# A change to a kernel

A Trainium2 kernel in Tile. Each change is traced through the code before it is run; then its result is given, and at the end why.

## The inputs

From the reference program:

~~~python
D_MODEL = 1024
BATCH = 1
SEQ = 256
DEPTH = 1
HEAD_DIM = 64
NSA_HEADS = 8
NSA_KV_HEADS = 2
NSA_GROUP = NSA_HEADS // NSA_KV_HEADS
SB_HEADS = 8
CMP_BLOCK = 32
CMP_STRIDE = 16
CMP_HIDDEN = HEAD_DIM
SEL_BLOCK = 64
SEL_TOPK = 16
WINDOW = 512
NSA_QBLOCK = 64
SB_QBLOCK = 128
N_BUCKETS = 32
MAX_DISTANCE = 128
D_FF = 4 * D_MODEL
EPS = 1e-6
FORCED_BONUS = 1e4
NEG_BLOCK = -1e9
NEG_LOGIT = -1e30
Q_A_W = NSA_HEADS * HEAD_DIM
KV_A_W = NSA_KV_HEADS * HEAD_DIM
GATE_A_W = NSA_HEADS * 3
SB_W = SB_HEADS * HEAD_DIM
IN_SPLITS = (Q_A_W, KV_A_W, KV_A_W, KV_A_W, KV_A_W, KV_A_W, KV_A_W, GATE_A_W, SB_W, SB_W, SB_W, D_MODEL, D_MODEL)
IN_WIDTH = Q_A_W + 6 * KV_A_W + GATE_A_W + 3 * SB_W + 2 * D_MODEL
MEM_LEN = 256
CHUNK = 128
SG_GROUPS = 8
SG_GROUP_DIM = 64
SG_WIDTH = SG_GROUPS * SG_GROUP_DIM
MLA_HEADS = 8
MLA_NOPE = 64
MLA_ROPE = 32
MLA_V = 64
MLA_QK = MLA_NOPE + MLA_ROPE
MLA_Q_RANK = 384
MLA_KV_RANK = 256
MLA_WIDTH = MLA_HEADS * MLA_V
MEM_HEADS = 4
COL_U = 0
def setup_inputs(seed=0):
    out = dict(first_inputs(seed))
    for name, value in second_inputs(seed + 1).items():
        if name != "x":
            out[name + "_2"] = value
    return out
def setup_inputs(seed=0):
    import zlib
    import numpy as np
    out = dict(_drawn_inputs(seed))
    spreads = {}
    factors = {'rel_bias': 3.27,
     'norm1_g': 8.0,
     'norm2_g': 5.325,
     'cmp_k_w1': 3.374,
     'cmp_k_w2': 3.211,
     'q_norm_g': 8.0,
     'k_norm_g': 8.0,
     'ffn1_norm_2': 2.901,
     'mix_norm_2': 2.846,
     'b_gate_2': 21.573,
     'sg_ln_g_2': 39.058,
     'sg_ln_b_2': 64.0,
     'mla_cq_norm_2': 8.0,
     'mla_ckv_norm_2': 8.0,
     'mla_q_norm_2': 8.0,
     'mla_k_norm_2': 8.0,
     'mem_norm_2': 8.0,
     'mem_q_norm_2': 8.0,
     'mem_k_norm_2': 8.0,
     'ffn2_norm_2': 10.623,
     'sg_b_2': 6.536}
    for name, (base, spread) in spreads.items():
        noise = np.random.default_rng([zlib.crc32(name.encode()), seed]).standard_normal(out[name].shape)
        drawn = base * np.exp(spread * noise) if base else spread * noise
        out[name] = __import__('jax').numpy.asarray(drawn.astype(out[name].dtype))
    for name, factor in factors.items():
        out[name] = (out[name] * factor).astype(out[name].dtype)
    return out
~~~

## The kernel

This version passes the check below. Parts that the changes do not touch are left out, as marked.

~~~python
import math
from contextlib import ExitStack
import numpy as np
import concourse.bass as bass
import concourse.tile as tile
from concourse import mybir
F32 = mybir.dt.float32
F32R = mybir.dt.float32r
I32 = mybir.dt.int32
AF = mybir.ActivationFunctionType
OP = mybir.AluOpType
AX = mybir.AxisListType
P = 128
T = 256
D = 1024
KD = 8
# ... lines 17 to 27 left out
def _plan():
# ... lines 29 to 46 left out
    ma = vb + 512
    mb = ma + D
# ... lines 49 to 51 left out
        for nm, c0, c1 in (("z1a", kv0, kv0 + 512), ("z1b", kv0 + 512, g0 + 24), ("z1c", q0, 512)):
# ... lines 53 to 59 left out
    for nm, c in (("qb", qb), ("kb", kb)):
# ... lines 61 to 68 left out
        for nm, c in (("ma", ma), ("mb", mb)):
# ... lines 70 to 104 left out
    for nm, c in (("u2", cu), ("qm", cq)):
# ... lines 106 to 176 left out
        out.append(np.ascontiguousarray(np.concatenate([c[n] for n in names], axis=1)))
# ... lines 178 to 196 left out
def _pack(a):
# ... lines 198 to 228 left out
    w1 = np.stack([a["cmp_k_w1"].reshape(16, P, 64), a["cmp_v_w1"].reshape(16, P, 64)])
    w1 = np.ascontiguousarray(w1.transpose(2, 0, 1, 3))
# ... lines 231 to 305 left out
        hi = self.hi_pool.tile([P, 1024], F32R, tag="whi", name=f"ph{self.seq}")
        lo = self.lo_pool.tile([P, 1024], F32R, tag="wlo", name=f"pl{self.seq}")
        self.nc.scalar.activation(hi, t, AF.Copy)
        self.nc.gpsimd.tensor_tensor(lo, t, hi.bitcast(F32), op=OP.subtract)
# ... lines 310 to 323 left out
    def fill(self, la=4, most=3):
# ... lines 325 to 346 left out
def _model(es, tc, nc, x_in, mem_in, wst, sm_in, rows_in, w1_in, cw2_in, sgw_in, posi_in, cst_in, cst1_in, oh_in, out, dbg):
    ACT, DVE, PE, POOL = nc.scalar, nc.vector, nc.tensor, nc.gpsimd
# ... lines 349 to 354 left out
    xp = es.enter_context(tc.tile_pool(name="xT", bufs=2))
# ... lines 356 to 367 left out
    def rot(*tags):
        turn[tags] = turn.get(tags, -1) + 1
        return ps(tags[turn[tags] % len(tags)])
# ... lines 371 to 373 left out
    def wbank():
        return rot("w0", "w1")
    def tbank():
        return rot("t0", "t1")
    def debug(name, ap):
        if name in dbg:
            nc.gpsimd.dma_start(dbg[name], ap)
    def mm(o, l, r, start, stop):
        PE.matmul(o, l, r, start=start, stop=stop, skip_group_check=True)
# ... lines 383 to 409 left out
    def ada(label, raw):
        nm, sec, k = label
# ... lines 412 to 431 left out
        DVE.scalar_tensor_tensor(accs[sec], raw, c, accs[sec], op0=OP.mult, op1=OP.add)
# ... lines 433 to 440 left out
    for n, (f0, f1) in enumerate(PARTS):
# ... lines 442 to 457 left out
        nc.gpsimd.dma_start(t, bass.AP(tensor=rows_in.tensor, offset=rows_in.offset + o + off, ap=[[0, P], [1, t.shape[1]]]))
# ... lines 459 to 467 left out
    def split_bank(bank, hi, lo, view=None):
        src = bank if view is None else view(bank)
        ACT.activation(hi, src, AF.Copy)
        DVE.tensor_tensor(lo, src, hi.bitcast(F32), op=OP.subtract)
    class Norm:
# ... lines 473 to 477 left out
        def square(self, h):
            j = sc.tile([P, 512], F32, tag="junk", name="junk", bufs=1)
# ... lines 480 to 482 left out
        def gain(self, h):
            sl = slice(h * 512, h * 512 + 512)
            DVE.tensor_tensor(self.xn[h], xr[:, self.t, sl], self.gB[:, sl], op=OP.mult)
        def pre(self):
# ... lines 487 to 490 left out
        def post(self, h):
            t = self.t
            b = tbank()
            for j in range(4):
                mm(b[:, j * P:(j + 1) * P], self.xn[h][:, j * P:(j + 1) * P], self.dg, True, True)
            if self.shC is None:
                hi, lo = (z[:, 4 * h:4 * h + 4, t * P:(t + 1) * P] for z in self.Y)
                z = b.rearrange("p (f q) -> p f q", f=4)
                ACT.activation(hi, z, AF.Copy)
# ... lines 500 to 502 left out
            for z, c, hi, lo in blocks:
                ACT.activation(hi, z, AF.Identity, bias=c)
            def rest():
# ... lines 506 to 513 stand in the diff
            if t == 1 and mid:
                mid()
            b = banks[t] if banks else lbank()
            for s, lab in enumerate(labels):
                hi, lo = S.use(lab)
                for j, k in enumerate(ks_of[s]):
                    for w in (hi, lo):
                        mm(b[:, :width], XH[:, k, t * P:(t + 1) * P], w[:, j * width:(j + 1) * width], k == 0 and w is hi, False)
                for j, k in enumerate(ks_of[s]):
                    mm(b[:, :width], XL[:, k, t * P:(t + 1) * P], hi[:, j * width:(j + 1) * width], False, k == KD - 1)
# ... lines 524 to 526 left out
                    evac(t, b)
                S.fill()
                if tick:
                    tick(3 * len(ks_of[s]) * width / 2400)
            outs.append(b)
        return outs
    KS2 = [(0, 1), (2, 3), (4, 5), (6, 7)]
    def lin_A(dst, hi, lo, XH, XL, nk=8, w0=0, k0=0, tick=None):
        for k in range(nk):
            sl = slice((w0 + k) * P, (w0 + k + 1) * P)
            mm(dst, hi[:, sl], XH[:, k0 + k, :], k == 0, False)
            mm(dst, hi[:, sl], XL[:, k0 + k, :], False, False)
# ... lines 539 to 544 stand in the diff
            hi, lo = S.use(lab)
            lin_A(b[:, i * 256:i * 256 + 256], hi, lo, XH, XL, tick=bg.tick)
            S.done(lab)
            S.fill()
        return b
    class Background:
        def __init__(self):
            self.now, self.live = 0.0, []
        def add(self, *gens):
            for g in gens:
                self.live.append([self.now, g])
# ... lines 556 to 562 left out
        def tick(self, cost):
# ... lines 564 to 576 left out
    bg = Background()
# ... lines 578 to 584 left out
    ACT.activation(sc_c, S_("c"), AF.Silu)
# ... lines 586 to 589 left out
    mm(b[:8, :384], tb[:33], oh, True, True)
    brow = sp.tile([8, 384], F32, name="brow")
    ACT.activation(brow, b[:8, :384], AF.Copy)
# ... lines 593 to 598 left out
    for t in range(2):
        ACT.activation(xn1[:, t], xr[:, t], AF.Copy, scale=rx[:, t:t + 1])
    xnT = sp.tile([P, 8, T], F32, name="xnT")
    def x_transposes(h):
        for t in range(2):
            b = tbank()
            transpose4(xn1[:, t], 4 * h, b)
            ACT.activation(xnT[:, 4 * h:4 * h + 4, t * P:(t + 1) * P], b.rearrange("p (f q) -> p f q", f=4), AF.Copy)
# ... lines 607 to 610 left out
        nc.sync.dma_start(NB, bass.AP(tensor=d.tensor, offset=d.offset + 1, ap=[[1, P], [384, 8], [1, 256]]))
    S.hooks[S.chunk_of(("qb", 0)) + 3] = skew
    onesr = per.tile([P, 1], F32R, name="onesr")
    ACT.activation(onesr, C("ones"), AF.Copy)
    def column_sum(parts, h):
        b = wbank()
        for i in range(2):
            mm(b, onesr.to_broadcast([P, P]), parts[i][:, h * 512:h * 512 + 512], i == 0, i == 1)
        return b
    cols = sp.tile([P, 2, 8], F32, name="cols")
    XH, XL = new_xT("u1")
    flat = xn1.rearrange("p a b -> p (a b)")
    uf = [flat[:, f * T:f * T + T] for f in (0, 1, 4, 5, 2, 3, 6, 7)]
    zw = {"z1a": 512, "z1b": 280, "z1c": 512}
    zb = {"z1a": (ps("a3"), ps("a2")), "z1b": (ps("w0"), ps("w1")), "z1c": (ps("a0"), ps("a1"))}
    def first_norm(n):
        f0, f1 = PARTS[n]
        w = f1 - f0
# ... lines 629 to 641 left out
        for i in range(2):
            for f in range(f0, f1):
                o = (i * w + f - f0) * P
                for j, a in enumerate(sums):
                    mm(cb[:, i * w + f - f0:i * w + f - f0 + 1], a[:, o:o + P], C("ones"), j == 0, j == len(sums) - 1)
# ... lines 647 to 651 left out
        for f in range(f0, f1):
            ACT.activation(XH[:, f], xnT[:, f], AF.Identity, scale=cols[:, 1, f:f + 1], bias=cols[:, 0, f:f + 1])
            (POOL if f - f0 > 1 else DVE).tensor_scalar(uf[f], xnT[:, f], cols[:, 1, f:f + 1], cols[:, 0, f:f + 1], op0=OP.mult, op1=OP.add)
        for f in range(f0, f1):
            DVE.tensor_tensor(XL[:, f], uf[f], XH[:, f].bitcast(F32), op=OP.subtract)
    def first_products(n, nm, evac):
        f0, f1 = PARTS[n]
        w = zw[nm]
        for i in range(f0 // 2, f1 // 2):
            hi, lo = S.use((nm, i))
            for t in range(2):
                for j in range(2):
                    k = 2 * i + j
                    mm3(zb[nm][t][:, :w], XH[:, k, t * P:(t + 1) * P], XL[:, k, t * P:(t + 1) * P],
                        hi[:, j * w:(j + 1) * w], lo[:, j * w:(j + 1) * w], k == 0, k == KD - 1)
                if k == KD - 1:
                    evac(t, zb[nm][t])
            S.done((nm, i))
# ... lines 670 to 672 left out
    for n in range(len(PARTS) - 1):
        for nm in zw:
            if nm == "z1c":
                first_norm(n + 1)
            first_products(n, nm, None)
# ... lines 678 to 681 left out
    mp = mixA.enter_context(tc.tile_pool(name="mix1", bufs=1))
    prepA = ExitStack()
    pp = prepA.enter_context(tc.tile_pool(name="prep1", bufs=1, side="right"))
    WK = mixA.enter_context(tc.tile_pool(name="mix1w", bufs=1))
    cw2 = mp.tile([64, 2, 64], F32, name="cw2")
# ... lines 687 to 690 left out
    VS = mp.tile([P, 2, 256], F32, name="VS")
    QT = mp.tile([P, 4, T], F32, name="QT")
    KT = mp.tile([P, 2, 2, T], F32, name="KT")
    KCT = mp.tile([P, 2, 30], F32, name="KCT")
    POOL.memset(KCT, 0.0)
    VBD = mp.tile([120, 8, 64], F32, name="VBD")
    PCT = mp.tile([120, T], F32, name="PCT")
    GA = mp.tile([P, 2, 24], F32, name="GA")
    QBT = mp.tile([P, 4, T], F32, name="QBT")
    KBT = mp.tile([P, 4, T], F32, name="KBT")
    VB = mp.tile([P, 2, 512], F32, name="VB")
# ... lines 702 to 767 left out
        kb_ = ps("w0")
# ... lines 769 to 779 left out
        b = ps("w1")
# ... lines 781 to 805 left out
        DVE.tensor_reduce(mn, e, axis=AX.X, op=OP.min)
# ... lines 807 to 812 left out
        DVE.tensor_reduce(mn, e, axis=AX.X, op=OP.add)
# ... lines 814 to 828 left out
    def nsa(lane, tag, units):
        yield from wait("exp")
        for h, br in units:
# ... lines 832 to 841 left out
            for t, sl, _ in parts:
                ACT.activation(s[:, sl], s[:, sl], AF.Exp, bias=mn[:, t:t + 1], scale=-1.0, accum_out=su[:, t:t + 1])
# ... lines 844 to 846 left out
            for t, sl, _ in parts:
                DVE.tensor_scalar(s[:, sl], s[:, sl], su[:, t:t + 1], GA[:, t, 3 * h + 1 + br:3 * h + 2 + br], op0=OP.mult, op1=OP.mult)
# ... lines 849 to 853 left out
            ACT.activation(pt, b[:, :384], AF.Copy)
# ... lines 855 to 857 left out
            while g and (nsa_n[0] < 8 or bg.now < nsa_n[2]):
                yield 0.0, 0.4
            if nsa_b[g] is None:
                nsa_b[g] = ps("a3")
                for pair in range(2):
                    mm(nsa_b[g][:, pair * 256:pair * 256 + 256],
# ... lines 864 to 867 left out
            mm(ob, v[0], pt[:, 0:256], False, False)
            mm(ob[:, 128:256], v[1], pt[:, 256:384], False, True)
            nsa_n[g] += 1
            if nsa_n[g] == 8:
                nsa_n[2] = bg.now + 0.75
                split_bank(nsa_b[g], OTH[:, 2 * g:2 * g + 2], OTL[:, 2 * g:2 * g + 2], lambda z: z.rearrange("p (a q) -> p a q", a=2))
# ... lines 874 to 876 left out
        POOL.affine_select(v, v, pattern=[[0, 2], [1, P]], compare_op=OP.is_gt, fill=0.0, base=0, channel_multiplier=-1)
    def stick():
        yield from wait("exp", "kb", "cmp")
        ob = None
        for h in range(8):
            o, pair = 64 * (h % 2), h // 2
            b = ps("t1")
            mm(b[:, 0:256], KBT[o:o + 64, pair, 0:P], QBT[o:o + 64, pair, :], True, False)
            mm(b[:, 256:384], KBT[o:o + 64, pair, P:T], QBT[o:o + 64, pair, P:T], False, False)
# ... lines 886 to 893 left out
            mm(b[:, 0:256], C("negtri"), z[:, 0:256], False, False)
            mm(b[:, 256:384], C("negtri"), z[:, 256:384], False, False)
            mm(b[:, 128:256], C("negones").to_broadcast([P, P]), z[:, 256:384], False, True)
# ... lines 897 to 904 left out
            mm(u, VB[:, 0, h * 64:h * 64 + 64], a[:, 0:256], True, False)
            mm(u[:, 128:256], VB[:, 1, h * 64:h * 64 + 64], a[:, 256:384], False, True)
            if h in (3, 7):
                g = h // 4
                split_bank(ob, OTH[:, 4 + 2 * g:6 + 2 * g], OTL[:, 4 + 2 * g:6 + 2 * g], lambda z: z.rearrange("p (a q) -> p a q", a=2))
            yield 0.64, 0.0
    lin_set[0] = ("a0", "a1")
    for nm, parts in (("z1a", ((ZT, 0, 0, 384), (VS, 0, 384, 128))),
                         ("z1b", ((ZT, 384, 0, 128), (VS, 128, 128, 128), (ZT, 512, 256, 24))),
                         ("z1c", ((ZT, 536, 0, 512),))):
        def evac(t, b):
            for dst, o, i, n in parts:
                ACT.activation(dst[:, t, o:o + n], b[:, i:i + n], AF.Copy)
        first_products(len(PARTS) - 1, nm, evac)
        flags.add(nm)
    bg.add(prep_c(), prep_k())
    bg.tick(0.0)
    debug("zt", ZT.rearrange("p a b -> p (a b)"))
    OTH, OTL = new_xT("ot")
    units = [(2 * g + i, br) for g in range(4) for br in range(2) for i in range(2)]
    bg.add(chain(wait("exp"), cmp_attn()), stick(), *[nsa(i, tg, units[i::3]) for i, tg in enumerate(("w0", "w1", "t0"))])
    for nm, dst, scl in (("qb", QBT, 0.125), ("kb", KBT, 1.0)):
        for m in (0, 2):
            b = lin_A_pair((nm, m), (nm, m + 1), XH, XL)
            ACT.activation(dst[:, m:m + 2], b.rearrange("p (a q) -> p a q", a=2), AF.Copy, scale=scl)
    flags.add("kb")
    lin_B([("vb", i) for i in range(4)], KS2, 512, XH, XL, bg.tick, evac=lambda t, b: ACT.activation(VB[:, t], b, AF.Copy))
    flags.add("vb")
    bg.until(lambda: "cmp" in flags)
    prepA.close()
    sgA = ExitStack()
    sgp = sgA.enter_context(tc.tile_pool(name="sgA", bufs=1, side="right"))
# ... lines 937 to 941 left out
    def ada_row(sec, parts, dst, plus_one_times=None):
        for h in range(2):
            b = column_sum(parts, h)
            if plus_one_times is None:
                ACT.activation(dst[:, h * 512:h * 512 + 512], b, AF.Copy)
            else:
                DVE.scalar_tensor_tensor(dst[:, h * 512:h * 512 + 512], b, 1.0, plus_one_times[:, h * 512:h * 512 + 512],
                                         op0=OP.add, op1=OP.mult)
            bg.tick(0.43)
        S.drop(parts[2])
    parts = None
    for m in range(8):
        if parts:
            ada_row(2, parts, gate1)
            parts = ()
        if S.at > S.index[("ada", 2, 7)] and parts is None:
            parts = S.put(accs[2])
        b = lin_A_pair(("ma", m), ("mb", m), XH, XL)
        ACT.activation(SG[:, m], b.rearrange("p (a q) -> p a q", a=2), AF.Copy)
    S.until(("ada", 4, 7))
    b = wbank()
    for f in range(8):
        mm(b[:, f:f + 1], accs[3][:, f * P:(f + 1) * P], C("ones"), True, True)
    ACT.activation(sh2, b[:, :8], AF.Copy)
# ... lines 966 to 972 stand in the diff
        ACT.activation(XH[:, m], src, AF.Copy)
        DVE.tensor_tensor(XL[:, m], src, XH[:, m].bitcast(F32), op=OP.subtract)
    ACT.activation(SG[:, 0], SG[:, 0], AF.Sigmoid)
    for m in range(8):
        hi, lo = S.use(("up", m))
        if m == 2:
            ada_row(4, parts, g2, g2)
        if m < 7:
            ACT.activation(SG[:, m + 1], SG[:, m + 1], AF.Sigmoid)
        b = lbank()
        lin_A(b[:, 0:256], hi, lo, OTH, OTL, nk=4, w0=0, k0=0)
        lin_A(b[:, 256:512], hi, lo, OTH, OTL, nk=4, w0=4, k0=4)
        S.done(("up", m))
        S.fill()
        g = SG[:, m]
        DVE.tensor_tensor(g, b.rearrange("p (a q) -> p a q", a=2), g, op=OP.mult)
        (POOL if m < 7 else DVE).tensor_tensor(g[:, 0], g[:, 0], g[:, 1], op=OP.add)
# ... lines 990 to 996 stand in the diff
        ACT.preload_act_table_set("sqrt_and_others")
        for h in range(2):
            for t in range(2):
                b = lbank()
                for i in range(4):
                    hi, lo = S.use((nm, h, i))
                    for j in range(2):
                        k = 2 * i + j
                        mm3(b, XH[:, k, t * P:(t + 1) * P], XL[:, k, t * P:(t + 1) * P], hi[:, j * 512:j * 512 + 512],
                            lo[:, j * 512:j * 512 + 512], k == 0, k == 7)
                    if t == 1:
                        S.done((nm, h, i))
# ... lines 1009 to 1016 left out
                if h == 1:
                    nr[t].pre()
# ... lines 1019 to 1023 left out
    def res_gate(gate, room):
        def f(t, h, b):
            sl = slice(h * 512, h * 512 + 512)
            g = room(h)
            DVE.tensor_tensor(g, b, gate[:, sl], op=OP.mult)
            DVE.tensor_tensor(xr[:, t, sl], xr[:, t, sl], g, op=OP.add)
        return f
    def res_scale(s):
        def f(t, h, b):
            sl = slice(h * 512, h * 512 + 512)
            DVE.scalar_tensor_tensor(xr[:, t, sl], b, s, xr[:, t, sl], op0=OP.mult, op1=OP.add)
        return f
    SGf = SG.rearrange("p a b q -> p (a b q)")
    X, post1 = out_proj("wo", XH, XL, res_gate(gate1, lambda h: SGf[:, 2560 + 512 * h:3072 + 512 * h]), g2, sh2, "u2", SGf)
    mixA.close()
    debug("h1", xr.rearrange("p a b -> p (a b)"))
    def down_mm(lab, H, bank, j, n, t, h):
        hi, lo = S.use(lab)
        sl = slice(h * 512, h * 512 + 512)
        mm3(bank, H[0][:, t * P:(t + 1) * P], H[1][:, t * P:(t + 1) * P], hi[:, sl], lo[:, sl], j == 0, j == n - 1)
# ... lines 1044 to 1049 left out
    def down_tail(labs, Hs, banks, n, resid, gB, name, room):
        last = gB is None
        if not last:
            Y = new_xT(name)
# ... lines 1054 to 1056 left out
        def finish(t, h):
# ... lines 1058 to 1063 left out
            if h == 1:
                nr[t].pre()
        for t in range(2):
            for h in range(2):
                for i, (lab, j) in enumerate(labs):
# ... lines 1069 to 1112 left out
        DVE.tensor_scalar(nn, nn, MAGIC, None, op0=OP.subtract)
# ... lines 1114 to 1123 left out
    def mem_kv(half, between, then):
        lin_B([("kvm", half, i) for i in range(4)], KS2, 512, MH, ML, None, between, banks=[wbank(), wbank()],
              evac=lambda t, b: ACT.activation((km, vmem)[half][:, t], b, AF.Copy))
        then()
    def mem_keys():
# ... lines 1129 to 1132 left out
        DVE.tensor_reduce(kss, j.rearrange("p (h d) -> p h d", h=8), axis=AX.X, op=OP.add)
# ... lines 1134 to 1136 left out
        DVE.tensor_tensor(k8, k8, rk[:, :, None].to_broadcast([P, 8, P]), op=OP.mult)
        yield 0.0, 3.0
        for t in range(2):
            b = tbank()
            transpose4(km[:, t], 0, b)
            ACT.activation(kmT[:, :, t * P:(t + 1) * P], b.rearrange("p (f q) -> p f q", f=4), AF.Copy, scale=S_("gkm"))
            yield 0.43, 2.5
    hidA = ExitStack()
    hid = hidA.enter_context(tc.tile_pool(name="hid1", bufs=6))
    f1 = row_bcast("ffn1_norm_2", gp.tile([P, D], F32, tag="g", name="f1"))
# ... lines 1147 to 1156 stand in the diff
        ACT.activation(HH, r2, AF.Copy)
        DVE.tensor_tensor(HL, r2, HH.bitcast(F32), op=OP.subtract)
        for i in range(2):
            Hs[2 * p + i] = (HH[:, i], HL[:, i])
    room = hid.tile([P, 2048 + 256], F32, name="room1", bufs=1)
    hh = [[hid.tile([P, 2, T], F32R, tag=tg, name=f"{tg}{p}") for tg in ("hh", "hl")] for p in range(2)]
    r4 = []
    def head(t, b):
        r = hid.tile([P, 512], F32, tag="r", name=f"rh{t}", bufs=2)
        ACT.activation(r, b, AF.Relu)
        DVE.scalar_tensor_tensor(r, b, 0.0, r, op0=OP.max, op1=OP.mult)
# ... lines 1168 to 1177 stand in the diff
            for t in range(2):
                tb_ = tbank()
                transpose4(r4[t], 0, tb_)
                for q in range(2):
                    split_bank(tb_[:, q * 256:q * 256 + 256].rearrange("p (f q) -> p f q", f=2), hh[q][0][:, :, t * P:(t + 1) * P],
# ... lines 1183 to 1189 stand in the diff
            kvp = kvA.enter_context(tc.tile_pool(name="kv", bufs=1, side="right"))
            kmT = kvp.tile([P, 4, T], F32, name="kmT")
            vmem = kvp.tile([P, 2, 512], F32, name="vmem")
            memA = ExitStack()
            mt = memA.enter_context(tc.tile_pool(name="mem", bufs=1, side="right"))
# ... lines 1195 to 1201 left out
        if p == 4:
            bg.add(mem_norm(), rope_table())
        bg.tick(5.2)
# ... lines 1205 to 1207 left out
        if p == 14:
            for h in range(2):
                b = column_sum(parts, h)
                ACT.activation(gate2[:, h * 512:h * 512 + 512], b, AF.Copy)
            S.drop(parts[2])
        for q in _downs(p):
            for j in (2 * q, 2 * q + 1):
                down_tile(("m2", j), Hs.pop(j), banks, j, NHID1)
                bg.tick(2.6)
    bg.drain()
    X, late, post1 = down_tail([(("m2", j), j) for j in range(NHID1 - 4, NHID1)], Hs, banks, NHID1,
                      res_gate(gate2, lambda h: hid.tile([P, 512], F32, tag="r", name=f"rg{h}", bufs=2)), f1, "x1", room)
    mem_kv(0, late, post1)
    hidA.close()
    block1.close()
    debug("h2", xr.rearrange("p a b -> p (a b)"))
# ... lines 1224 to 1233 stand in the diff
            DVE.tensor_tensor(HL, r, HH.bitcast(F32), op=OP.subtract)
            Hs[j] = (HH, HL)
        room = hid.tile([P, 2048 + 256], F32, name=f"{pre}room", bufs=1) if gB is not None else None
        hh = [[hid.tile([P, T], F32R, tag=tg, name=f"{pre}{tg}{i}") for tg in ("hh", "hl")] for i in range(2)]
        r2 = []
        def first(t, b):
            r = hid.tile([P, T], F32, tag="r", name=f"{pre}rh{t}", bufs=2)
            ACT.activation(r, b[:, :256], AF.Silu)
            DVE.tensor_tensor(r, r, b[:, 256:512], op=OP.mult)
# ... lines 1243 to 1252 stand in the diff
                tb_ = tbank()
                for t in range(2):
                    for i in range(2):
                        PE.transpose(tb_[:, i * T + t * P:i * T + (t + 1) * P], r2[t][:, i * P:(i + 1) * P], ident)
# ... lines 1257 to 1263 stand in the diff
            if j >= TAIL:
                down_tile((pre, "d", j - TAIL), Hs.pop(j - TAIL), banks, j - TAIL, FFT)
                bg.tick(2.6)
        bg.drain()
        return down_tail([((pre, "d", j), j) for j in range(FFT - TAIL, FFT)], Hs, banks, FFT, res_scale(0.5), gB, name, room)
    gp = es.enter_context(tc.tile_pool(name="gb2", bufs=1))
    mixg = row_bcast("mix_norm_2", gp.tile([P, D], F32, tag="g", name="mixg"))
    hidA = ExitStack()
    hid = hidA.enter_context(tc.tile_pool(name="hid2", bufs=7))
    X, late, post1 = swiglu("f1", X, None, mixg, "hmix", mem_keys)
    XH, XL = X
# ... lines 1275 to 1277 left out
    debug("x1", xr.rearrange("p a b -> p (a b)"))
    mixB = ExitStack()
    mp = mixB.enter_context(tc.tile_pool(name="mix2", bufs=1))
    stage1 = ExitStack()
    s1p = stage1.enter_context(tc.tile_pool(name="mix2a", bufs=1, side="right"))
    sgw = s1p.tile([P, 8, P], F32, name="sgw")
    nc.gpsimd.dma_start(sgw, sgw_in)
    POOL.affine_select(sgw, sgw, pattern=[[0, 8], [1, P]], compare_op=OP.is_ge, fill=0.0, base=0, channel_multiplier=-1)
# ... lines 1286 to 1289 left out
    qg = row_bcast("mla_q_norm_2", mp.tile([P, 96], F32, name="qg"))
    kg = row_bcast("mla_k_norm_2", mp.tile([P, 96], F32, name="kg"))
# ... lines 1292 to 1295 left out
    KR = mp.tile([P, 2, 32], F32, name="KR")
    VM = mp.tile([P, 2, 8, 64], F32, name="VM")
    pq = mixB.enter_context(tc.tile_pool(name="mix2q", bufs=1))
# ... lines 1299 to 1304 left out
    for bn in range(2):
        def evac(t, b):
            if bn == 0:
                ACT.activation(ZC[:, t, 0:336], b[:, :336], AF.Copy)
            else:
                ACT.activation(ZC[:, t, 336:640], b[:, :304], AF.Copy)
                ACT.activation(KR[:, t], b[:, 304:336], AF.Copy)
        lin_B([("z2a", bn, k) for k in (0, 3, 6)], [(0, 1, 2), (3, 4, 5), (6, 7)], 336, XH, XL, evac=evac)
    CH = s1p.tile([P, 5, T], F32R, name="CH")
    CL = s1p.tile([P, 5, T], F32R, name="CL")
    sskr = mp.tile([P, 2], F32, name="sskr")
    OT3H = mp.tile([P, 4, T], F32R, name="OT3H")
    OT3L = mp.tile([P, 4, T], F32R, name="OT3L")
    def prep_c():
        ss = s1p.tile([P, 2, 2], F32, name="ssc")
        for t in range(2):
            j = s1p.tile([P, 672], F32, tag="jc", name=f"jc{t}")
            ACT.activation(j[:, :384], ZC[:, t, :384], AF.Square, accum_out=ss[:, 0, t:t + 1], scale=float(384 ** -0.5))
            ACT.activation(j[:, 384:640], ZC[:, t, 384:640], AF.Square, accum_out=ss[:, 1, t:t + 1], scale=float(256 ** -0.5))
            ACT.activation(j[:, 640:672], KR[:, t], AF.Square, accum_out=sskr[:, t:t + 1])
# ... lines 1325 to 1338 left out
    def spatial():
# ... lines 1340 to 1356 left out
        for gg in range(2):
            b = wbank()
            for g in range(4):
                mm(b[:, g * P:(g + 1) * P], sgw[:, 4 * gg + g], VG[:, :, (4 * gg + g) * 64:(4 * gg + g + 1) * 64], True, True)
            ya = YA[:, :, gg * 256:gg * 256 + 256].rearrange("p c (g d) -> p c g d", g=4)
            pv = b.rearrange("p (g c d) -> p c g d", g=4, c=2)
            bb_ = S_("sgb")[:, 4 * gg:4 * gg + 4][:, :, None].to_broadcast([P, 4, 64])
# ... lines 1364 to 1367 left out
        for f2 in range(2):
# ... lines 1369 to 1372 left out
            split_bank(b, OT3H[:, 2 * f2:2 * f2 + 2], OT3L[:, 2 * f2:2 * f2 + 2], lambda z: z.rearrange("p (a q) -> p a q", a=2))
            yield 0.43, 0.75
        flags.add("spatial")
    def prep_m():
        ss = pq.tile([P, 8], F32, name="ssm2")
        for t in range(2):
            j = s1p.tile([P, 672], F32, tag="jc", name=f"jm{t}")[:, :512]
            ACT.activation(j, QM[:, t], AF.Square, scale=float(128 ** -0.5))
            DVE.tensor_reduce(ss[:, 4 * t:4 * t + 4], j.rearrange("p (h d) -> p h d", h=4), axis=AX.X, op=OP.add)
# ... lines 1382 to 1386 left out
        for t in range(2):
            q4 = QM[:, t].rearrange("p (h d) -> p h d", h=4)
            DVE.tensor_tensor(q4, q4, r[:, 4 * t:4 * t + 4][:, :, None].to_broadcast([P, 4, P]), op=OP.mult)
# ... lines 1390 to 1392 left out
            ACT.activation(QMT[:, :, t * P:(t + 1) * P], b.rearrange("p (f q) -> p f q", f=4), AF.Copy, scale=gqm)
# ... lines 1394 to 1396 left out
    bg.add(prep_c())
    lin_set[0] = ("a0", "a1")
    for nm, dst, fn in (("v2", VG, AF.Gelu), ("u2", UG, AF.Gelu), ("qm", QM, AF.Copy)):
        lin_B([(nm, i) for i in range(4)], KS2, 512, XH, XL, bg.tick, evac=lambda t, b: ACT.activation(dst[:, t], b, fn))
        flags.add(nm)
        if nm == "v2":
            bg.add(spatial())
    bg.add(prep_m())
    bg.until(lambda: "prep_c" in flags)
    def small_lin(nm, nk, k0, width, tags):
        bb = [ps(tg) for tg in tags]
        for k in range(nk):
            hi, lo = S.use((nm, k))
            for t in range(2):
                for h in range(2):
                    sl = slice(h * width, (h + 1) * width)
                    mm3(bb[2 * t + h][:, :width], CH[:, k0 + k, t * P:(t + 1) * P], CL[:, k0 + k, t * P:(t + 1) * P], hi[:, sl],
                        lo[:, sl], k == 0, k == nk - 1)
            S.done((nm, k))
            S.fill()
            if tags[0] == "a0":
                bg.tick(12 * width / 2400)
        return bb
    bb = small_lin("uq", 3, 0, 384, ("a0", "a1", "a2", "a3"))
    for i in range(4):
        h = 4 * (i % 2)
        ACT.activation(QL[:, i // 2, h:h + 4].rearrange("p a b -> p (a b)"), bb[i][:, :384], AF.Copy)
    bb = small_lin("ukv", 2, 3, 512, ("w0", "w1", "t0", "t1"))
    for i in range(4):
        h = 4 * (i % 2)
        z = bb[i].rearrange("p (h d) -> p h d", h=4)
        ACT.activation(KN[:, i // 2, h:h + 4, 0:64], z[:, :, 0:64], AF.Copy)
        ACT.activation(VM[:, i // 2, h:h + 4], z[:, :, 64:128], AF.Copy)
    bg.until(lambda: flags.issuperset(("spatial", "jc")))
    stage1.close()
    WK = mixB.enter_context(tc.tile_pool(name="mix2w", bufs=1))
    stage2 = ExitStack()
    s2p = stage2.enter_context(tc.tile_pool(name="mix2b", bufs=1, side="right"))
    XBH, XBL = new_xT("ot3")
    GT = s2p.tile([P, 24, T], F32, name="GT")
    gq2 = s2p.tile([96, 1], F32, name="gq2")
    gk2 = s2p.tile([96, 1], F32, name="gk2")
    QK = {}
    def prep2():
        s2 = -float(96 ** -0.5)
# ... lines 1442 to 1447 left out
        for t in range(2):
# ... lines 1449 to 1453 left out
            DVE.tensor_reduce(ssq[:, t, 0:8], j, axis=AX.X, op=OP.add)
            DVE.tensor_reduce(ssq[:, t, 8:16], j2, axis=AX.X, op=OP.add)
# ... lines 1456 to 1460 left out
        def rope(dst, src, gB, sh, tmp):
            for t in range(2):
                cs = cost[:, t][:, None, :].to_broadcast([P, sh, 16])
                sn = sint[:, t][:, None, :].to_broadcast([P, sh, 16])
                s, d, tm = src[:, t], dst[:, t], tmp[:, t]
                DVE.tensor_tensor(s, s, gB[:, 64:96][:, None, :].to_broadcast([P, sh, 32]), op=OP.mult)
# ... lines 1467 to 1480 left out
        for t in range(2):
            rr = r[:, t, 0:8][:, :, None]
            DVE.tensor_tensor(QL[:, t, :, 0:64], QL[:, t, :, 0:64], rr.to_broadcast([P, 8, 64]), op=OP.mult)
            DVE.tensor_tensor(QL[:, t, :, 64:96], rq[:, t], rr.to_broadcast([P, 8, 32]), op=OP.mult)
            yield 0.0, 0.0
            rr = r[:, t, 8:16][:, :, None]
            DVE.tensor_tensor(KN[:, t, :, 0:64], KN[:, t, :, 0:64], rr.to_broadcast([P, 8, 64]), op=OP.mult)
            DVE.tensor_tensor(KN[:, t, :, 64:96], rkp[:, t].to_broadcast([P, 8, 32]), rr.to_broadcast([P, 8, 32]), op=OP.mult)
# ... lines 1489 to 1491 left out
    def heads():
        yield from wait("prep2")
        for g in range(2):
# ... lines 1495 to 1497 left out
            for nm, src, gc in (("q", QL, gq2), ("k", KN, gk2)):
                d = s2p.tile([96, 4, T], F32, tag=f"{nm}T2", name=f"{nm}T2_{g}")
                dsts.append(d)
                for t in range(2):
                    b = ps("t1")
                    for h in range(4):
                        PE.transpose(b[:96, h * P:(h + 1) * P], src[:, t, 4 * g + h], ident)
                    ACT.activation(d[:, :, t * P:(t + 1) * P], b[:96].rearrange("p (f q) -> p f q", f=4), AF.Copy, scale=gc)
                    yield 0.43, 1.2
            QK[g] = dsts
    nm_ = C("nm")
    mla_b = [None, None]
    def mla(lane, tag, hs):
        for h in hs:
# ... lines 1512 to 1516 left out
            mm(b[:, 0:128], q[:, h % 4, 0:P], k[:, h % 4, 0:P], True, True)
            mm(b[:, 128:384], q[:, h % 4, P:T], k[:, h % 4, :], True, True)
# ... lines 1519 to 1522 left out
            parts = ((0, slice(0, 128), slice(128, 256)), (1, slice(128, 384), slice(0, 256)))
            for t, sl, nb in parts:
                DVE.tensor_tensor_reduce(s[:, sl], b[:, sl], nm_[:, nb], 1.0, 3e38, op0=OP.add, op1=OP.min, accum_out=mn[:, t:t + 1])
            for t, sl, _ in parts:
                ACT.activation(s[:, sl], s[:, sl], AF.Exp, bias=mn[:, t:t + 1], scale=-1.0, accum_out=su[:, t:t + 1])
            yield 0.64, 3.35
            DVE.reciprocal(su, su)
            for t, sl, _ in parts:
                DVE.tensor_scalar(s[:, sl], s[:, sl], su[:, t:t + 1], None, op0=OP.mult)
# ... lines 1532 to 1536 left out
            ACT.activation(pt, b[:, :384], AF.Copy)
            yield 0.33, 4.4
            while g and (mla_n[0] < 4 or bg.now < mla_n[3]):
# ... lines 1540 to 1544 left out
            mm(ob, VM[:, 0, h], pt[:, 0:256], True, False)
            mm(ob[:, 128:256], VM[:, 1, h], pt[:, 256:384], False, True)
            mla_n[g] += 1
            if mla_n[g] == 4:
                mla_n[3] = bg.now + 3.5
                split_bank(mla_b[g], XBH[:, 2 * g:2 * g + 2], XBL[:, 2 * g:2 * g + 2], lambda z: z.rearrange("p (a q) -> p a q", a=2))
            yield 0.64, 0.0
    def mem():
        yield from wait("prep_m", "sqrt")
        ob = None
        for h in range(4):
            b = ps("t0")
# ... lines 1557 to 1559 left out
            for t in range(2):
                mm(b[:, t * T:(t + 1) * T], QMT[:, h, t * P:(t + 1) * P], kmT[:, h], True, True)
            DVE.tensor_reduce(mn, b.rearrange("p (t m) -> p t m", t=2), axis=AX.X, op=OP.min)
# ... lines 1563 to 1569 left out
            b = ps("t0")
# ... lines 1571 to 1574 left out
            ACT.activation(pt, b, AF.Copy)
# ... lines 1576 to 1578 left out
            for k in range(2):
                mm(ob[:, (h % 2) * T:(h % 2 + 1) * T], vmem[:, k, h * P:(h + 1) * P], pt[:, k * T:(k + 1) * T], k == 0, k == 1)
            if h % 2 == 1:
                split_bank(ob, XBH[:, 4 + h - 1:4 + h + 1], XBL[:, 4 + h - 1:4 + h + 1], lambda z: z.rearrange("p (a q) -> p a q", a=2))
            yield 0.85, 0.0
    bg.add(prep2(), mem(), heads(), mla(0, "w0", range(0, 8, 2)), mla(1, "w1", range(1, 8, 2)))
    for m in range(0, 24, 2):
        if m == 8:
            bg.until(lambda: "prep2" in flags)
        b = lin_A_pair(("gt", m), ("gt", m + 1), XH, XL)
        for i in range(2):
# ... lines 1590 to 1596 stand in the diff
    lin_set[0] = ("a0", "a1", "a2")
    for m in range(8):
        hi, lo = S.use(("brab", m))
        if m < 7:
            ACT.activation(G3[:, :, m + 1], G3[:, :, m + 1], AF.Sigmoid)
        b = lbank()
        lin_A(b[:, 0:256], hi, lo, OT3H, OT3L, nk=4, w0=0, k0=0)
        lin_A(b[:, 256:512], hi, lo, XBH, XBL, nk=4, w0=4, k0=0)
        S.done(("brab", m))
        S.fill()
        g = [GT[:, 8 * i + m] for i in range(3)]
        DVE.tensor_tensor(g[0], b[:, 0:256], g[0], op=OP.mult)
        DVE.tensor_tensor(g[1], b[:, 256:512], g[1], op=OP.mult)
        POOL.tensor_tensor(g[0], g[0], g[1], op=OP.add)
        hi, lo = S.use(("brc", m))
        b = wbank()
        lin_A(b[:, 0:256], hi, lo, XBH, XBL, nk=4, w0=0, k0=4)
        S.done(("brc", m))
        S.fill()
        DVE.tensor_tensor(g[2], b[:, 0:256], g[2], op=OP.mult)
        (POOL if m < 7 else DVE).tensor_tensor(g[2], g[2], g[0], op=OP.add)
        if m:
            split_to(XH, XL, m - 1, GT[:, 15 + m])
    split_to(XH, XL, 7, GT[:, 23])
    f2 = row_bcast("ffn2_norm_2", gp.tile([P, D], F32, tag="g", name="f2"))
    X, post1 = out_proj("wo2", XH, XL, res_scale(1.0), f2, None, "x3", GT.rearrange("p a q -> p (a q)"))
    mixB.close()
    hidA = ExitStack()
    hid = hidA.enter_context(tc.tile_pool(name="hid3", bufs=7))
    debug("x2", xr.rearrange("p a b -> p (a b)"))
    swiglu("f2", X, post1, None, "out")
# ... lines 1628 to 1630 left out
_ORDER = ["x", "mem", "wst", "sm", "rows", "w1", "cw2", "sgw", "posi", "cst", "cst1", "oh"]
def kernel(**inputs):
# ... lines 1633 to 1638 left out
    for name in _ORDER:
        a = np.ascontiguousarray(packed[name])
        arrays[f"in_{name}_dram"] = a
        args.append(nc.dram_tensor(f"in_{name}_dram", a.shape, mybir.dt.from_np(a.dtype), kind="ExternalInput").ap())
# ... lines 1643 to 1647 left out
~~~

## The check

Each version is built for the chip and then run in the instruction-level simulator with its race detector on. The run must end, and the outputs must be finite and agree with the reference within bounds. A version can fail by a data race, a semaphore race, a deadlock, NaN or inf, wrong values, a read of memory that it has not written, or a refusal by the build. The simulator fills memory that was never written with NaN and refuses most reads of bytes that still belong to an earlier tile. Tile gives a tile its slot at its first write; tiles of one tag take their slots in the order in which the code first writes them, while other ready work may be reordered; a deadlock over slots is found when the kernel is built.

## Change 1, to the kernel above

~~~diff
--- before.py
+++ after.py
@@ -506,8 +506,13 @@
                 for z, c, hi, lo in blocks:
                     DVE.scalar_tensor_tensor(lo, z, c, hi.bitcast(F32), op0=OP.add, op1=OP.subtract)
             return rest
+    class Halves(tuple):
+        def __new__(cls, tile):
+            self = tuple.__new__(cls, (tile[:, :, 0], tile[:, :, 1]))
+            self.both = tile
+            return self
     def new_xT(name, n=8):
-        return (xp.tile([P, n, T], F32R, tag="xh", name=f"{name}_h"), xp.tile([P, n, T], F32R, tag="xl", name=f"{name}_l"))
+        return Halves(xp.tile([P, n, 2, T], F32R, tag="x", name=name))
     def lin_B(labels, ks_of, width, XH, XL, tick=None, mid=None, banks=None, evac=None):
         outs = []
         for t in range(2):
@@ -539,6 +544,16 @@
             mm(dst, lo[:, sl], XH[:, k0 + k, :], False, k == nk - 1)
             if tick and k % 4 == 3:
                 tick(12 * 256 / 2400)
+    def lin_wide(b, hi, lo, X):
+        for k in range(KD):
+            sl = slice(k * P, (k + 1) * P)
+            mm(b, hi[:, sl], X.both[:, k].rearrange("p a q -> p (a q)"), k == 0, False)
+            mm(b[:, 0:T], lo[:, sl], X[0][:, k], False, k == KD - 1)
+    def fbank():
+        return rot("w0", "w1", "t0", "t1")
+    def fold(dst, b):
+        ACT.activation(dst, b[:, T:2 * T], AF.Copy)
+        DVE.tensor_tensor(dst, b[:, 0:T], dst, op=OP.add)
     def lin_A_pair(la, lb, XH, XL):
         b = lbank()
         for i, lab in enumerate((la, lb)):
@@ -966,7 +981,6 @@
     parts = S.put(accs[4])
     S.until(("up", 2))
     bg.drain()
-    debug("ot", OTH.bitcast(F32).rearrange("p a b -> p (a b)"))
     XH, XL = new_xT("mg")
     lin_set[0] = ("a0", "a1", "a2")
     def split_to(XH, XL, m, src):
@@ -990,7 +1004,6 @@
         if m:
             split_to(XH, XL, m - 1, SG[:, m - 1, 0])
     split_to(XH, XL, 7, SG[:, 7, 0])
-    debug("mg", XH.bitcast(F32).rearrange("p a b -> p (a b)"))
     def out_proj(nm, XH, XL, resid, gB, shC, name, room):
         Y = new_xT(name)
         nr = [Norm(t, gB, Y, room, shC) for t in range(2)]
@@ -1147,10 +1160,8 @@
     banks = [ps(f"a{i}") for i in range(4)]
     Hs = {}
     gate2 = gp.tile([P, D], F32, tag="gate", name="gate2")
-    def relu2(p, b):
-        r = hid.tile([P, 512], F32, tag="r", name=f"r{p}", bufs=2)
-        ACT.activation(r, b, AF.Relu)
-        DVE.scalar_tensor_tensor(r, b, 0.0, r, op0=OP.max, op1=OP.mult)
+    def relu2(p, r):
+        DVE.scalar_tensor_tensor(r, r, 0.0, r, op0=OP.max, op1=OP.mult)
         HH = hid.tile([P, 2, T], F32R, tag="hh", name=f"hh{p}")
         HL = hid.tile([P, 2, T], F32R, tag="hl", name=f"hl{p}")
         r2 = r.rearrange("p (a q) -> p a q", a=2)
@@ -1168,10 +1179,12 @@
         r4.append(r)
     lin_B([("m1h", i) for i in range(4)], KS2, 512, X[0], X[1], None, post1, banks=[wbank(), wbank()], evac=head)
     for p in range(2, NHID1 // 2):
-        b = wbank()
+        r = hid.tile([P, 512], F32, tag="r", name=f"r{p}", bufs=2)
         for i in range(2):
             hi, lo = S.use(("m1", 2 * p + i))
-            lin_A(b[:, i * 256:i * 256 + 256], hi, lo, X[0], X[1])
+            b = fbank()
+            lin_wide(b, hi, lo, X)
+            fold(r[:, i * T:i * T + T], b)
             S.done(("m1", 2 * p + i))
             S.fill()
         if p == 2:
@@ -1183,7 +1196,7 @@
                                hh[q][1][:, :, t * P:(t + 1) * P])
             for j in range(4):
                 Hs[j] = tuple(z[:, j % 2] for z in hh[j // 2])
-        relu2(p, b)
+        relu2(p, r)
         if p == 3:
             sgA.close()
             kvA = ExitStack()
@@ -1224,10 +1237,10 @@
     def swiglu(pre, X, mid, gB, name, side=None):
         banks = [ps(f"a{i}") for i in range(4)]
         Hs = {}
-        def hidden(j, b):
-            r = hid.tile([P, T], F32, tag="r", name=f"{pre}r{j}", bufs=2)
-            ACT.activation(r, b[:, :256], AF.Silu)
-            DVE.tensor_tensor(r, r, b[:, 256:512], op=OP.mult)
+        def hidden(j, g, u):
+            ACT.activation(g, g, AF.Silu)
+            DVE.tensor_tensor(u, g, u, op=OP.mult)
+            r = u
             HH = hid.tile([P, T], F32R, tag="hh", name=f"{pre}hh{j}")
             HL = hid.tile([P, T], F32R, tag="hl", name=f"{pre}hl{j}")
             ACT.activation(HH, r, AF.Copy)
@@ -1243,10 +1256,13 @@
             r2.append(r)
         lin_B([(pre, "h", i) for i in range(4)], KS2, 512, X[0], X[1], None, mid, banks=[wbank(), wbank()], evac=first)
         for j in range(2, FFT):
-            b = wbank()
-            for i, p in enumerate("gu"):
+            gu = []
+            for p in "gu":
                 hi, lo = S.use((pre, p, j))
-                lin_A(b[:, i * 256:i * 256 + 256], hi, lo, X[0], X[1])
+                b = fbank()
+                lin_wide(b, hi, lo, X)
+                gu.append(hid.tile([P, T], F32, tag=p, name=f"{pre}{p}{j}", bufs=2))
+                fold(gu[-1], b)
                 S.done((pre, p, j))
                 S.fill()
             if j == 2:
@@ -1257,7 +1273,7 @@
                 for i in range(2):
                     split_bank(tb_[:, i * T:i * T + T], *hh[i])
                     Hs[i] = hh[i]
-            hidden(j, b)
+            hidden(j, *gu)
             if j == 4 and side:
                 bg.add(side())
             bg.tick(5.2)
@@ -1590,7 +1606,6 @@
             ACT.activation(GT[:, m + i], b[:, i * 256:i * 256 + 256], AF.Identity, bias=S_("bg")[:, m + i:m + i + 1])
     S.until(("brc", 0))
     bg.drain()
-    debug("ot3", OT3H.bitcast(F32).rearrange("p a b -> p (a b)"))
     XH, XL = new_xT("mg2")
     G3 = GT.rearrange("p (b m) q -> p b m q", b=3)
     ACT.activation(G3[:, :, 0], G3[:, :, 0], AF.Sigmoid)
~~~

### Trace

1. The hunks, in order.
 - `Halves` and `new_xT`: two tiles, tags "xh" and "xl", become one `[P, n, 2, T]` F32R tile, tag "x", in `xp` (bufs=2).
 - `lin_wide`, `fbank`, `fold`: a 512-column product, a rotation over PSUM tags w0, w1, t0, t1, and an ACT plus DVE evacuation.
 - The debugs of "ot", "mg" and "ot3" are removed.
 - `relu2` takes an SBUF tile `r` instead of a bank.
 - The `m1` loop allocates `r` (tag "r", bufs=2) before the products and folds two banks into its halves.
 - `hidden` takes `g` and `u`; the swiglu loop creates tags "g" and "u" in `hid`, bufs=2 each.

2. `Halves`. `tuple.__new__(cls, (tile[:, :, 0], tile[:, :, 1]))` gives two views `[P, 8, T]`, with step 2T between k values. A tuple subclass has an instance dictionary, so `self.both = tile` is legal. `XH, XL = new_xT("u1")` and `for z in self.Y` each yield two items. The parameter `tile` hides the module only inside `__new__`. Views cut before the first write also appear in `s1p.tile([P, 672], ...)[:, :512]`, so a slice is symbolic. Every printed use indexes dim 1 and then slices T, and partitions still come from dim 0. The view would not merge in `"p a b -> p (a b)"`; the three printed lines that did so are the deleted debugs. Whether an omitted line does the same cannot be seen.

3. Space and slots of tag "x". One tile is 8·2·256·4 = 16384 bytes, two are 32 KiB; before, four tiles of 8 KiB took the same. Printed order: u1, ot, mg, u2, x1, hmix, ot3, mg2, x3. Does a merged tile outlive its slot? mg is third: it needs u1 released. u1 is last read by `lin_A_pair(("ma", m), ("mb", m), XH, XL)`, before `new_xT("mg")`. u2 needs ot, last read in the "up" loop, before `out_proj`. x1 needs mg, read by "wo". ot3 needs x1, read by swiglu "f1". mg2 needs hmix, last read by "gt". x3 needs ot3, last read by "brc". Each reader stands ahead of the new writer, so no cycle appears.

4. `lin_wide`, k=0: `X.both[:, 0].rearrange("p a q -> p (a q)")` is contiguous, 2·256 = 512 columns, the moving limit and one 2 KiB bank. `start` is true, so the first matmul overwrites all 512 columns. Then `lo` times `X[0][:, 0]` accumulates on 0:256. At k=3 both add; at k=7 the second carries stop. Columns 256:512 never see stop: does that matter? The PSUM page of the Trainium skill states that `last_mm` has no observable effect, and `mm` passes `skip_group_check=True`. Result: 0:256 holds hi·XH + lo·XH, 256:512 holds hi·XL. Their sum is the three terms of `lin_A`.

5. `fold`: `ACT.activation(dst, b[:, T:2 * T], AF.Copy)`, then `DVE.tensor_tensor(dst, b[:, 0:T], dst, op=OP.add)`. The DVE has one PSUM input, within the rule of one. Both engines touch one bank, yet DVE needs `dst` from ACT, and Tile also orders same-bank pairs. The next matmul into that tag waits for both readers through the tile's release. No conflict remains.

6. Tags w0, w1, t0, t1. `ps` is called for every `fbank()`, with a turn separate from `wbank` and `tbank`. At p=2: the `m1h` banks hold w0 and w1, read by `head` before the loop; then fbank gives w0 and w1, `tbank` gives t0 and t1 for the transposes, and p=3 gets t0 and t1. Each earlier tile's accesses precede the new first write. Can a background generator hold t0 with PE work still to come? Ticks fall only after `relu2`/`hidden` and `down_tile`, when main code holds no fbank. `mem_keys` does `tbank()`, `transpose4` and the ACT copy with no yield between. `mem_norm` and `rope_table` are left out, so their use of banks across a yield cannot be read.

7. Tag "r" at p=2. `head` made rh0 and rh1, which fill both slots. The new line `r = hid.tile([P, 512], F32, tag="r", name=f"r{p}", bufs=2)` is first written by `fold(r[:, 0:256], b)`, and in code that stands before `transpose4(r4[t], 0, tb_)`, the last reader of rh0. Does this deadlock? The ACT copy into r2 waits for rh0's release, hence for PE transposes traced later. What do those wait for? rh0's data, complete; a t bank, free once the earlier norm work has read it; and nothing folded. On PE ahead of them stand `lin_wide` for i=0 into w0 and for i=1 into w1, two different banks, so neither waits for a fold.

8. The same place, continued. Could the second product need w0 again? No: fbank has four tags, and the two products take two neighbours in the rotation. The weights of both products, ("m1", 4) and ("m1", 5), were split by `S.fill()` before the first fold. `split_bank` after the transposes writes `hh[q]`, and rh0's transposes do not wait for it. So PE reaches rh0's transposes, rh0 is released and r2 gets its slot. The blocked fold is first in tag order, and PE's ready work may pass it. The edge runs fold → transpose → nothing back: a stall, not a cycle. r3 at p=3 takes rh1's slot, whose transposes are already traced. At p=9, r9 takes the slot of r7, whose readers HH and HL are done in code. At the last p the same holds, then the rg tiles follow.

9. `relu2`: `scalar_tensor_tensor(r, r, 0.0, r, op0=OP.max, op1=OP.mult)` gives max(r,0)·r, equal to the former relu squared. In and out coincide exactly. Both halves of `r` are written by the folds for i=0 and i=1.

10. swiglu, j=2: gu[0] is the gate, gu[1] the up product, from `for p in "gu"`. `ACT.activation(g, g, AF.Silu)`, then `DVE.tensor_tensor(u, g, u, op=OP.mult)`: the same product as before. Tags "g" and "u" are not "r", so step 7's inversion is absent here: r2[0] and r2[1] stay until transposed. Each iteration frees its g and u after the HL subtract; bufs=2 is enough at j=3 and at the last j. `HH`, `HL` and `Hs` are unchanged.

11. Space in `hid2`: hh and hl 14 KiB, room 9, r 2, g and u 4, so 29 KiB, against `hid1`'s 24 + 9 + 4 = 37 KiB, which stood beside block 1. `hid3` has no room tile. The growth is small; the exact total cannot be formed.

12. `X.both` in the loops: X must be the `Halves` object. `out_proj` makes `Y = new_xT(name)` and `down_tail` likewise; their return lines are left out, but `XH, XL = X` and `X[0]` fit Y itself. Is XL complete before `both` is read? `lin_B` with `post1` as mid has already traced reads of X[1] for both t, so the writes stand earlier and Tile orders them.

13. Weighing. No certain fault stands in the printed lines. The riskiest new access is the first write of r2 while rh0 and rh1 hold both slots; it closes on `b = fbank()`, which keeps PE from waiting for the fold before the transposes. The remainder lies in unseen lines (return values, a stray rearrange, `mem_norm`). The forecast is a pass, with deadlock as the likeliest alternative.

Verdict before the run: it passes the check (chance of passing: 80 in 100).

### Result

The version passed the check. It also gave the right result on a Trainium2 chip.

## Why change 1 passed

A near version was refused by the build:

~~~text
AssertionError: Matmult output 0 (ps_a0_3_599): the access pattern [[512, 128], [0, 2], [1, 256]] ([step, count] pairs, steps in elements) names some elements more than once. No semaphore wait can go between two writes of one instruction, and bass does not define which of them stays (an accumulating DMA loses additions). Name each element once, or split the instruction into several, each waiting for the one before to complete.
  line 933, in _model: b = lin_A_pair((nm, m), (nm, m + 1), XU)
  line 551, in lin_A_pair: lin_A(b[:, i * 256:i * 256 + 256], hi, lo, X, tick=bg.tick)
  line 544, in lin_A: mm(twice, hi[:, sl], X.both[:, k0 + k], False, k == nk - 1)
[cut]
~~~

From that version to this one (the hunks that bear on the fault; 14 others are left out):

~~~diff
--- before.py
+++ after.py
@@ -537,17 +537,27 @@
         return outs
     KS2 = [(0, 1), (2, 3), (4, 5), (6, 7)]
-    def lin_A(dst, hi, lo, X, nk=8, w0=0, k0=0, tick=None):
-        twice = dst[:, None, :].to_broadcast([P, 2, T])
+    def lin_A(dst, hi, lo, XH, XL, nk=8, w0=0, k0=0, tick=None):
         for k in range(nk):
             sl = slice((w0 + k) * P, (w0 + k + 1) * P)
-            mm(dst, lo[:, sl], X[0][:, k0 + k, :], k == 0, False)
-            mm(twice, hi[:, sl], X.both[:, k0 + k], False, k == nk - 1)
+            mm(dst, hi[:, sl], XH[:, k0 + k, :], k == 0, False)
+            mm(dst, hi[:, sl], XL[:, k0 + k, :], False, False)
+            mm(dst, lo[:, sl], XH[:, k0 + k, :], False, k == nk - 1)
             if tick and k % 4 == 3:
                 tick(12 * 256 / 2400)
-    def lin_A_pair(la, lb, X):
+    def lin_wide(b, hi, lo, X):
+        for k in range(KD):
+            sl = slice(k * P, (k + 1) * P)
+            mm(b, hi[:, sl], X.both[:, k].rearrange("p a q -> p (a q)"), k == 0, False)
+            mm(b[:, 0:T], lo[:, sl], X[0][:, k], False, k == KD - 1)
+    def fbank():
+        return rot("w0", "w1", "t0", "t1")
+    def fold(dst, b):
+        ACT.activation(dst, b[:, T:2 * T], AF.Copy)
+        DVE.tensor_tensor(dst, b[:, 0:T], dst, op=OP.add)
+    def lin_A_pair(la, lb, XH, XL):
         b = lbank()
         for i, lab in enumerate((la, lb)):
             hi, lo = S.use(lab)
-            lin_A(b[:, i * 256:i * 256 + 256], hi, lo, X, tick=bg.tick)
+            lin_A(b[:, i * 256:i * 256 + 256], hi, lo, XH, XL, tick=bg.tick)
             S.done(lab)
             S.fill()
@@ -926,10 +936,10 @@
     bg.tick(0.0)
     debug("zt", ZT.rearrange("p a b -> p (a b)"))
-    OTH, OTL = OT = new_xT("ot")
+    OTH, OTL = new_xT("ot")
     units = [(2 * g + i, br) for g in range(4) for br in range(2) for i in range(2)]
     bg.add(chain(wait("exp"), cmp_attn()), stick(), *[nsa(i, tg, units[i::3]) for i, tg in enumerate(("w0", "w1", "t0"))])
     for nm, dst, scl in (("qb", QBT, 0.125), ("kb", KBT, 1.0)):
         for m in (0, 2):
-            b = lin_A_pair((nm, m), (nm, m + 1), XU)
+            b = lin_A_pair((nm, m), (nm, m + 1), XH, XL)
             ACT.activation(dst[:, m:m + 2], b.rearrange("p (a q) -> p a q", a=2), AF.Copy, scale=scl)
     flags.add("kb")
~~~

The change sends both halves of X through one pass of `hi`. That is safe only if the output names a separate PSUM element for each of the 2·256 moving columns. `mm(b, hi[:, sl], X.both[:, k].rearrange("p a q -> p (a q)"), k == 0, False)` does this: `b` is a whole bank of 512 fp32 columns, with hi·XH in 0:256 and hi·XL in 256:512. The `lo` product adds to 0:256, and `fold` adds the halves with one PSUM operand per engine instruction.

The near version left that sum to PSUM inside a single instruction. `twice = dst[:, None, :].to_broadcast([P, 2, T])` gave the output the pattern `[[512, 128], [0, 2], [1, 256]]`, so 256 elements in each partition were named twice. The build refused it at `mm(twice, hi[:, sl], X.both[:, k0 + k], False, k == nk - 1)`, reached from `b = lin_A_pair((nm, m), (nm, m + 1), XU)`. The deciding rule, that an instruction's output names each element once, comes from the message; the Trainium skill states it only for a DMA destination. What the chip does with the repeated output was not run.

In this version `lin_A` has its three separate matmuls again, and only `lin_wide` takes `X.both`. The other risk, r2's first write while rh0 and rh1 fill tag "r", built and ran.

The trace in hindsight. The forecast was right. Step 4 decided it: 512 distinct columns in one bank, with hi·XL kept apart, and step 5 closed the sum.

Step 2 is false in "the three printed lines that did so are the deleted debugs": two of them flattened a `Halves` view, `OTH` and `XH`; `OT3H` is its own dense tile, `mp.tile([P, 4, T], F32R, name="OT3H")`.

The sums of step 11, 29 and 37 KiB, recount. Steps 7 and 8 argued over slot order, and the build confirms that no cycle arises. Step 6 on `mem_norm` and `rope_table`, and step 12 on the return values, rested on left-out lines; the passing run settles both, as it does the fit in SBUF. Step 12's reason, "`lin_B` with `post1` as mid", does not hold for `swiglu("f1", X, None, mixg, "hmix", mem_keys)`, whose mid is None: there `post1` runs as `then()` in `mem_kv`, still ahead of the reads, so the conclusion stands.

To carry over. When two moving operands are merged into one wider matmul, check that the output pattern names each PSUM element once: a step-0 output that is meant to accumulate is refused by the build, while a full-width bank with a later add is accepted.
